# A change to a kernel

A Trainium2 kernel in raw Bass. Each change is traced through the code before it is run; then its result is given, and at the end why.

## The inputs

From the reference program:

~~~python
D_MODEL = 1024
BATCH = 1
SEQ = 256
DEPTH = 2
GRID_W = 64
CTX_LEN = 256
WIN_H = 8
WIN_W = 16
HD_A = 64
H_A = D_MODEL // 2 // HD_A
H_B = 4
DV_B = D_MODEL // 2 // H_B
DK_B = DV_B // 2
MLSTM_CHUNK = 64
HD_C = 128
H_C = D_MODEL // HD_C
KV_C = max(H_C // 4, 1)
Q_BLOCK = 128
ROPE_THETA = 10000.0
N_EXPERTS = 16
N_GROUPS = 4
EXP_PER_GROUP = N_EXPERTS // N_GROUPS
TOP_K = 2
D_FF_EXPERT = D_MODEL // 2
N_EVEN = (DEPTH + 1) // 2
N_ODD = DEPTH // 2
D_MIX = H_A * HD_A + H_B * DV_B
SIZES_EVEN = (H_A * HD_A, H_A * HD_A, H_A * HD_A,
              H_B * DK_B, H_B * DK_B, H_B * DV_B, H_B * DV_B, 4 * H_B)
D_IN_EVEN = sum(SIZES_EVEN)
SIZES_ODD = (H_C * HD_C, KV_C * HD_C, KV_C * HD_C)
D_IN_ODD = sum(SIZES_ODD)
EPS = 1e-6
NEG_BIG = -1e30
N_HEADS = 8
HEAD_DIM = 128
N_KV_HEADS = 2
ROPE_FRACTION_DIV = 4
ROPE_THETA_2 = 500000.0
IDX_HEADS = 8
IDX_DIM = 64
TOPK_MAX = 256
CONF_WIDTH = D_MODEL
CONF_KERNEL = 31
SC_WIDTH = D_MODEL
SC_KERNEL = 3
FFN_DIM = 2816
def setup_inputs(seed=0):
    out = dict(first_inputs(seed))
    for name, value in second_inputs(seed + 1).items():
        if name != "x":
            out[name + "_2"] = value
    return out
def setup_inputs(seed=0):
    import zlib
    import numpy as np
    out = dict(_drawn_inputs(seed))
    spreads = {}
    factors = {'na_q_norm_g': 8.0,
     'na_k_norm_g': 7.615,
     'na_rpb': 8.0,
     'gqa_q_norm_g': 5.25,
     'gqa_k_norm_g': 5.199,
     'q_norm_g_2': 5.98,
     'k_norm_g_2': 5.862,
     'conf_conv_b_2': 4.98,
     'conf_ln_b_2': 8.0,
     'ffn_conv_b_2': 4.958}
    for name, (base, spread) in spreads.items():
        noise = np.random.default_rng([zlib.crc32(name.encode()), seed]).standard_normal(out[name].shape)
        drawn = base * np.exp(spread * noise) if base else spread * noise
        out[name] = __import__('jax').numpy.asarray(drawn.astype(out[name].dtype))
    for name, factor in factors.items():
        out[name] = (out[name] * factor).astype(out[name].dtype)
    return out
~~~

## The kernel

This version passes the check below. Parts that the changes do not touch are left out, as marked.

~~~python
from contextlib import ExitStack
import numpy as np
import concourse.bass as bass
from concourse import mybir
F32 = mybir.dt.float32
BF16 = mybir.dt.bfloat16
ALU = mybir.AluOpType
ACT = mybir.ActivationFunctionType
AX = mybir.AxisListType.X
P = 128
D = 1024
KT = D // P
RING = 3
COLS = 512
# ... lines 15 to 18 left out
LT = S_LAT // P
# ... lines 20 to 26 left out
MQ, MK, MV, MO, MG = 1536, 1792, 2048, 2560, 3072
MQ0, MK0, MV0, MO0, MG0 = 0, MK - MQ, MV - MQ, MO - MQ, MG - MQ
H_C, KV_C, HD_C = 8, 2, 128
# ... lines 30 to 44 left out
        self.sem = sem
        self.n = 0
def build(nc, A, out):
    ctx = ExitStack()
    serial = [0]
    def sb(stack, name, shape, dt=F32):
        serial[0] += 1
        return stack.enter_context(nc.sbuf_tensor(name, shape, dt))
    def signal(name):
        return Signal(ctx.enter_context(nc.semaphore(name)))
    bank = [ctx.enter_context(nc.psum_tensor(f"bank{i}", [P, COLS], F32)) for i in range(8)]
    ring = [sb(ctx, f"ring{i}", [P, KT * COLS]) for i in range(RING)]
    x = sb(ctx, "x", [P, 4, D])
    hT = sb(ctx, "hT", [P, KT, 512])
# ... lines 59 to 77 left out
    mix_full, mix_kept = signal("mix_full"), signal("mix_kept")
# ... lines 79 to 81 left out
    block = ctx.enter_context(nc.Block())
    class Stage:
# ... lines 84 to 90 left out
            def _(eng):
                if before:
                    eng.wait_ge(stage_done.sem, before)
                fn(eng)
                eng.drain()
                eng.sem_inc(stage_done.sem, 1)
        def tensor(self, fn):
            self._run(block.tensor, fn)
        def vector(self, fn):
            self._run(block.vector, fn)
        def scalar(self, fn):
            self._run(block.scalar, fn)
        def gpsimd(self, fn):
            self._run(block.gpsimd, fn)
# ... lines 105 to 108 left out
    def stream(parts):
        n0 = chunks[0]
        @block.sync
        def _(sp):
            for j, pieces in enumerate(parts):
                n = n0 + j
                if n >= RING:
                    used, value = used_at[n - RING]
                    sp.wait_ge(used.sem, value)
                for off, src in pieces:
                    k, w = src.shape[1], src.shape[2]
                    if len(pieces) == 1:
                        dst = chunk(n)[:, 0:k * w].rearrange("p (k n) -> p k n", k=k)
                    else:
                        dst = chunk(n)[:, :].rearrange("p (k n) -> p k n", k=KT)[:, 0:k, off:off + w]
                    sp.dma_start(dst, src).then_inc(chunk_landed[n % RING].sem, 16)
                    chunk_landed[n % RING].n += 16
                landed_at[n] = chunk_landed[n % RING].n
# ... lines 127 to 129 left out
    used_at = {}
    def arrived(eng, n):
        eng.wait_ge(chunk_landed[n % RING].sem, landed_at[n])
    def rows(w):
        return w.rearrange("(t p) n -> p t n", p=P)
    silu_c = sb(ctx, "silu_c", [P, KT, 32])
    cond = sb(ctx, "cond_cols", [P, KT, 2])
    fold = sb(ctx, "fold_sb", [P, N_EXP])
    cond_of = fold[:, 0:2]
    router_w = sb(ctx, "router_w_sb", [P, KT, 32])
# ... lines 140 to 145 left out
    ml_gb = sb(ctx, "ml_gb", [P, 16])
    g_gain = sb(ctx, "g_gain", [P, 2, HD_C])
    g_rope = sb(ctx, "g_rope", [P, LT, 2, HD_C // 2])
    cond_landed, x_landed, params_landed = [signal(n) for n in ("cond_landed", "x_landed", "params_landed")]
    mod_params_landed = signal("mod_params_landed")
    bias_landed, second_landed, silu_ready = [signal(n) for n in ("bias_landed", "second_landed", "silu_ready")]
    def load(eng, sig, pairs):
        for dst, src in pairs:
            eng.dma_start(dst, src).then_inc(sig.sem, 16)
            sig.n += 16
    st = Stage()
    @st.scalar
    def _(act):
        load(act, cond_landed, [(cond[:, :, :], A["cond"]), (fold[:, :], A["fold"])])
        load(act, x_landed, [(x[:, CT:CT + LT, :], A["x"][0].rearrange("(m p) d -> p m d", p=P)),
                             (x[:, 0:CT, :], A["ctx"][0].rearrange("(m p) d -> p m d", p=P))])
        load(act, mod_params_landed,
             [(gcols[:, :, 0, :], A["norm_mix_cols"].rearrange("l p k -> p l k")),
              (gcols[:, :, 1, :], A["norm_ffn_cols"].rearrange("l p k -> p l k")),
              (bcols[:, :, :], A["ada_b_cols"].rearrange("l p k -> p l k"))])
    @st.gpsimd
    def _(pool):
        pool.memset(silu_c[:, :, :], 0.0)
        pool.memset(ident[:, :], 0.0)
        pool.memset(ones[:, :], 1.0)
        pool.memset(eps_col[:, :], EPS)
        pool.drain()
        pool.affine_select(out=ident[:, :], in_=ident[:, :], compare_op=ALU.not_equal, fill=1.0,
                           base=0, pattern=[[-1, P]], channel_multiplier=1)
# ... lines 175 to 177 left out
    ada_rows, ada_copied, ada_summed, ada_kept = [signal(f"ada_{n}") for n in ("rows", "copied", "summed", "kept")]
# ... lines 179 to 255 left out
    def begin():
        with ExitStack() as mem:
# ... lines 258 to 262 left out
            def _(sp):
                load(sp, params_landed,
                     [(router_w[:, :, :], A["router_w_wide"].rearrange("p (k n) -> p k n", k=KT)),
                      (router_b[:, :], A["router_b"].unsqueeze(0).to_broadcast([P, N_EXP])),
                      (na_gain[:, 0:1], A["na_q_gain"]), (na_gain[:, 1:2], A["na_k_gain"]), (na_window[:, :], A["window"]),
                      (ml_gb[:, :], A["mlstm_gate_b"].to_broadcast([P, 16])),
                      (g_gain[:, 0, :], A["gqa_q_norm_g"].to_broadcast([P, HD_C])),
                      (g_gain[:, 1, :], A["gqa_k_norm_g"].to_broadcast([P, HD_C])),
                      (g_rope[:, :, :, :], A["rope_grid"])])
# ... lines 272 to 294 left out
            def _(dve):
# ... lines 296 to 313 left out
                dve.wait_ge(params_landed.sem, params_landed.n)
# ... lines 315 to 351 left out
            def _(pe):
                for i in range(nt):
                    pe.wait_ge(rows_scaled.sem, r0 + i + 1)
                    for k in range(KT):
                        mm = pe.transpose(bank[2 * i + k // 4][:, (k % 4) * P:(k % 4 + 1) * P], xn[:, i, k * P:(k + 1) * P],
                                          ident[:, :])
                        if k % 4 == 3:
                            mm.then_inc(bank_full.sem, 1)
            @st.scalar
            def _(act):
                act.activation(stats[:, 1, roots], stats[:, 0, roots], ACT.Sqrt, scale=1.0 / D, bias=eps_col[:, :])\
                    .then_inc(act_out.sem, 1)
                for i, m in enumerate(tiles):
                    act.wait_ge(bank_full.sem, f0 + 2 * i + 1)
                    for k in range(4):
                        scale, shift = mods(m, k)
                        act.activation(hT[:, k, i * P:(i + 1) * P], bank[2 * i][:, k * P:(k + 1) * P], ACT.Identity,
                                       scale=scale, bias=shift)
# ... lines 370 to 389 left out
    def moe(l, tiles, gateb, extra, extra_free):
# ... lines 391 to 397 left out
        def sem(name):
            return ctx.enter_context(nc.semaphore(f"{name}{l}"))
        with ExitStack() as mem:
# ... lines 401 to 446 left out
            def _(sp):
                sp.wait_ge(stage_done.sem, extra_free)
                for j in range(N_BUF):
                    if j >= len(extra):
                        used, value = used_at[n0 + j - len(extra) - RING]
                        sp.wait_ge(used.sem, value)
                    load_weights(sp, j, slice(order[j][1], order[j][1] + 1))
# ... lines 454 to 634 left out
            def _(act):
                def finish(p, e):
# ... lines 637 to 639 left out
                    act.activation(ye[:, e % 2, 0:COLS], bank[6][:, :], ACT.Copy).then_inc(ye_ready, 1)
# ... lines 641 to 656 left out
                with act.Fori(0, n_passes(act)) as p:
                    for e in range(N_EXP + 1):
# ... lines 659 to 673 left out
                        if e < N_EXP:
                            act.wait_ge(up_done, p * 32 + (2 * e + 5))
                            act.wait_ge(hidden_turned, p * N_EXP + (e + 1))
                            act.activation(upped[:, 0:COLS], bank[2][:, :], ACT.Copy).then_inc(wide_kept, 1)
# ... lines 678 to 775 left out
    def moe_summed(l, tiles, gateb, extra, extra_free):
# ... lines 777 to 781 left out
        def sem(name):
            return ctx.enter_context(nc.semaphore(f"{name}{l}"))
        with ExitStack() as mem:
# ... lines 785 to 821 left out
            def _(sp):
                sp.wait_ge(stage_done.sem, extra_free)
                for j in range(N_BUF):
                    if j >= len(extra):
                        used, value = used_at[n0 + j - len(extra) - RING]
                        sp.wait_ge(used.sem, value)
                    load_weights(sp, j, slice(order[j][1], order[j][1] + 1))
# ... lines 829 to 1052 left out
            def _(act):
                def finish(p, e):
                    act.wait_ge(summed, p * 2 * N_EXP + (2 * e + 2))
                    if wide[e]:
                        act.wait_ge(down_done, p * parts[N_EXP] + (parts[e] + 5))
                        act.activation(ye[:, e % 2, 0:COLS], bank[6][:, :], ACT.Copy).then_inc(ye_ready, 1)
                    if rest[e]:
                        act.wait_ge(down_done, p * parts[N_EXP] + (parts[e + 1] + 4))
                        act.activation(ye[:, e % 2, COLS:], bank[7][:, 0:256], ACT.Copy).then_inc(ye_ready, 1)
                with act.Fori(0, n_passes(act)) as p:
                    for e in range(N_EXP + 1):
# ... lines 1064 to 1075 left out
                        if e < N_EXP and wide[e]:
                            act.wait_ge(up_done, p * 32 + (2 * e + 5))
                            act.wait_ge(hidden_turned, p * N_EXP + (e + 1))
                            act.activation(upped[:, 0:COLS], bank[2][:, :], ACT.Copy).then_inc(wide_kept, 1)
# ... lines 1080 to 1184 left out
    def route(l, mem, h_rows, h_stored, h_tok, rank, wgt, mine, placed, place_of, tables, iota, passes, nt, widths):
# ... lines 1186 to 1202 left out
        before = sb(mem, f"r_before{l}", [P, P])
# ... lines 1204 to 1257 left out
        def _(act):
            act.activation(warm[:, :], ones[:, 0:1], ACT.Sigmoid)
            act.wait_ge(bank_full.sem, f0 + LOGITS)
            act.activation(part[:, :], bank[0][:, 0:n_tok], ACT.Copy).then_inc(act_out.sem, 1)
            act.wait_ge(bank_full.sem, f0 + TURNED)
            act.activation(sc[:, :, :].rearrange("p m e -> p (m e)"), bank[1][:, 0:nt * N_EXP], ACT.Sigmoid)\
                .then_inc(act_out.sem, 1)
            for j in range(2 * nt):
                act.wait_ge(bank_full.sem, f0 + TURNED + j + 1)
                act.activation(h_tok[:, j // 2, (j % 2) * COLS:(j % 2 + 1) * COLS], bank[2 + j % 4][:, :], ACT.Copy)\
                    .then_inc(bank_free_act.sem, 1)
                if j % 2:
                    m = j // 2
                    act.wait_ge(bank_free_act.sem, b0 + j + 1)
                    act.dma_start(h_rows[m * P:(m + 1) * P, :], h_tok[:, m, :]).then_inc(h_stored, 16)
# ... lines 1273 to 1372 left out
    def even_mixer(gates, extra, extra_free):
        with ExitStack() as outer:
            early = sb(outer, "e_early", [P, 4 * H_B * (DV_B + 1) + 4 * H_B * DV_B])
            wo_landed = signal("wo_landed")
            heads_and_attention(gates, early, wo_landed, extra)
            extra_free[0] = stage_done.n
            project_even(gates, early, wo_landed)
    def heads_and_attention(gates, early, wo_landed, extra):
        with ExitStack() as mem:
            omix = extra[0][:, :].rearrange("p (i d) -> p i d", i=4)
            bias = extra[1][:, :].rearrange("p (t h s) -> p t h s", t=LT, h=H_A)
            va = extra[2][:, 0:2048].rearrange("p (i d) -> p i d", i=4)
            pT = extra[2][:, 2048:4096].rearrange("p (j d) -> p j d", j=4)
            qk = sb(mem, "e_qk", [P, 2, 4, 256])
# ... lines 1387 to 1389 left out
            mg = sb(mem, "e_mg", [P, 4, 16])
# ... lines 1391 to 1402 left out
            e_t = sb(mem, "e_e", [P, 2, 512])
# ... lines 1404 to 1406 left out
            part = e_t
            col = sb(mem, "e_col", [P, 4, 4])
            mqk = qk[:, :, :, :].rearrange("p b i c -> p (b i c)").rearrange("p (i c) -> p i c", i=4)
            rowI, rowF, rowM = e_t[0:8, 0, :], e_t[0:8, 1, :], pT[0:8, 0, :]
            gain, window = na_gain, na_window
            turned_tile = [1, 0, 3, 2]
            def sig(name):
# ... lines 1414 to 1422 stand in the diff
                sig(n) for n in ("max_full", "key_full", "exp_in", "exp_out", "weighed", "val_full", "val_kept")]
            hm_squared, hm_root, hm_ready = sig("hm_squared"), sig("hm_root"), sig("hm_ready")
            qk_squared, qk_root, qk_ready = heads_squared.sem, heads_root.sem, heads_ready.sem
# ... lines 1426 to 1441 stand in the diff
            rpb = A["na_rpb"]
            n_r, n_c = 15, 31
            loads = [(ng[:, :], A["mlstm_norm_g"].to_broadcast([P, H_B * DV_B]))]
# ... lines 1445 to 1451 left out
            loads += [(gates[0][:, g, s, :], A["ada_b"][0:1, p * D:(p + 1) * D].to_broadcast([P, D]))
                      for g, p in enumerate((2, 5)) for s in range(2)]
            loads += [(gates[1][:, g, 0, :], A["ada_b"][1:2, p * D:(p + 1) * D].to_broadcast([P, D]))
# ... lines 1455 to 1457 left out
            def take(name):
# ... lines 1459 to 1471 stand in the diff
            take("p2")
            rest.stream(1, 2)
            take("p3")
            @block.sync
            def _(sp):
                sp.wait_ge(val_full, 8)
                sp.wait_ge(hm_ready, 1)
                load(sp, wo_landed, [(early[:, 0:KT * COLS].rearrange("p (k n) -> p k n", k=KT),
                                      rows(A["even_w_out"][0])[:, :, 0:COLS])])
# ... lines 1481 to 1492 left out
            S, T, O = bank[2:4], bank[4:6], bank[6]
# ... lines 1494 to 1499 stand in the diff
                    for q in range(2):
                        for t in range(4):
                            dst = bank[2 + q][0:8, t * P:(t + 1) * P]
                            pe.matmul(dst, fw[:, t, q, :], ident[:, :], start=True, stop=False)
                            mm = pe.matmul(dst, bw[:, turned_tile[t], q, :], rev[:, :], start=False, stop=True)
                        mm.then_inc(prep_pe, 1)
                def slots_of_rows():
                    pe.wait_ge(prep_dve, ROWS_READY)
                    for t in range(4):
                        for q, r in enumerate((rowI, rowM, rowF)):
                            mm = pe.transpose(bank[4][:, (t * 3 + q) * 8:(t * 3 + q) * 8 + 8], r[:, t * P:(t + 1) * P],
                                              ident[0:8, 0:8])
                    mm.then_inc(prep_pe, 1)
                def columns_of_slots():
                    pe.wait_ge(prep_dve, SLOTS_READY)
                    for t in range(4):
                        mm = pe.matmul(bank[5][:, t * 24:(t + 1) * 24], rev[:, :],
                                       slotc[:, turned_tile[t], :, :].rearrange("p q r -> p (q r)"),
                                       start=True, stop=True)
# ... lines 1519 to 1525 stand in the diff
                    src = (0, 128, 256, 384)[b]
# ... lines 1527 to 1561 left out
                def turn_pair(p):
# ... lines 1563 to 1567 left out
                    for a in range(2):
                        for i in range(4):
                            mm = pe.transpose(T[a][:, i * P:(i + 1) * P], qk[:, p % 2, i, a * P:(a + 1) * P], ident[:, :])
# ... lines 1571 to 1616 left out
                def turn_out(n, k):
                    if n == 0:
                        pe.wait_ge(dense_kept, N_DENSE)
# ... lines 1620 to 1623 left out
                    if n >= 2:
                        pe.wait_ge(turned_kept, OTURN + n - 1)
# ... lines 1626 to 1631 stand in the diff
                        if g - at - 1 in rest.sums(f):
                            rest.add_up(pe, f, [g - at - 1])
                    for f, at in enumerate(products):
                        if g == at:
# ... lines 1636 to 1651 stand in the diff
                    if 1 <= n <= N_RUNS:
                        run_values(n - 1)
# ... lines 1654 to 1657 left out
                    if g > PAIR0 and (g - PAIR0 - 1) % 4 == 0 and (g - PAIR0 - 1) // 4 < 4:
                        turn_pair((g - PAIR0 - 1) // 4)
# ... lines 1660 to 1662 left out
                    if g < N_DENSE:
                        name, i = names[g // 4], g % 4
                        width = pieces[name][0]
# ... lines 1666 to 1671 left out
                        if g >= 2:
                            pe.wait_ge(dense_kept, g - 1)
# ... lines 1674 to 1679 stand in the diff
                        turn_probs(s - 1)
                    if 2 <= s <= N_STEPS + 1:
                        values(s - 2)
                    if g < N_DENSE:
                        for k in range(4, KT):
                            mm = pe.matmul(DENSE[g % 2][:, 0:width], hT[:, k, i * P:(i + 1) * P], wt[:, k, 0:width],
                                           start=False, stop=(k == KT - 1))
                        mm.then_inc(dense_full, 1)
                    for k in oturns.get(g, []):
# ... lines 1689 to 1691 left out
            def _(act):
                def keep(g):
# ... lines 1694 to 1702 stand in the diff
                    elif name == "o":
                        ins = act.activation(mo[:, i, :], b[:, :], ACT.Sigmoid)
                    else:
                        p = int(name[1])
                        act.activation(qk[:, p % 2, i, :], b[:, 0:256], ACT.Copy)
                        ins = act.activation(va[:, i, p * P:(p + 1) * P], b[:, 256:384], ACT.Copy)
                    ins.then_inc(dense_kept, 1)
                def turned_mlstm(b):
                    act.wait_ge(turned_full, b + 1)
                    dst = (mqT if b < 2 else mkT)[:, b % 2, :]
                    act.activation(dst, bank[2 + b][:, :], ACT.Copy, scale=DK_B ** -0.5 if b < 2 else 1.0)\
                        .then_inc(turned_kept, 1)
                def run(n):
                    for j in range(4):
# ... lines 1717 to 1719 left out
                        act.activation(e_t[:, q % 2, cols], e_t[:, q % 2, cols], ACT.Exp, scale=-1.0).then_inc(exp_out, 1)
# ... lines 1721 to 1735 left out
                def store(s):
                    p, m = s // 4, s % 4
                    act.wait_ge(o_full, s + 1)
                    for a in range(2):
                        c0 = (2 * p + a) * HD_A
                        ins = act.activation(omix[:, m, c0:c0 + HD_A], O[:, a * HD_A:(a + 1) * HD_A], ACT.Copy,
                                             scale=col[:, 3, 2 * (s % 2) + a:2 * (s % 2) + a + 1])
                    ins.then_inc(o_kept, 1)
# ... lines 1744 to 1749 stand in the diff
                for g in range(N_SLOTS):
                    if 1 <= g <= N_DENSE:
                        keep(g - 1)
# ... lines 1753 to 1769 stand in the diff
                    if g >= PAIR0 and (g - PAIR0) % 4 == 0 and (g - PAIR0) // 4 < 4:
                        act.wait_ge(qk_squared, (g - PAIR0) // 4 + 1)
                        act.activation(stats[:, 1, 0:16], stats[:, 0, 0:16], ACT.Sqrt, scale=1.0 / HD_A,
                                       bias=eps_col[:, :]).then_inc(qk_root, 1)
                    if g == PAIR0 + 1:
# ... lines 1775 to 1777 left out
                    if g > PAIR0 and (g - PAIR0 - 1) % 4 == 0 and (g - PAIR0 - 1) // 4 < 4:
                        turned_pair((g - PAIR0 - 1) // 4)
# ... lines 1780 to 1784 left out
                    for k in oturns.get(g, []):
                        turned_out(n_out, k)
                        n_out += 1
# ... lines 1788 to 1795 stand in the diff
                    dve.tensor_scalar(t1[:, :, :], mg[:, :, :], -1.0, None, ALU.mult)
                    dve.drain()
                    dve.tensor_tensor(t1[:, :, :], t1[:, :, :], mg[:, :, :], ALU.max).then_inc(prep_dve, 1)
                    dve.wait_ge(prep_act, G_LOG)
                    for dst, c in ((fw[:, :, 1, 0:4], 4), (bw[:, :, 1, 4:8], 12)):
                        dve.scalar_tensor_tensor(dst, mg[:, :, c:c + 4], 0.0, t1[:, :, c:c + 4], ALU.min, ALU.subtract)
                    dve.tensor_copy(fw[:, :, 0, 0:4], mg[:, :, 0:4])
                    dve.tensor_copy(bw[:, :, 0, 4:8], mg[:, :, 8:12]).then_inc(prep_dve, 1)
                def scan_rows():
                    dve.wait_ge(prep_pe, ROWS_FULL)
                    dve.tensor_copy(rowF, bank[3][0:8, :])
                    dve.memset(rowM, 1.0)
                    dve.drain()
                    dve.tensor_tensor_scan(rowI, rowM, rowF, 0.0, ALU.mult, ALU.add)
                    dve.drain()
                    dve.tensor_copy(rowF, rowI)
                    dve.tensor_tensor(rowI, bank[2][0:8, :], rowI, ALU.subtract)
                    dve.drain()
                    dve.tensor_tensor_scan(rowM, rowI, rowI, -BIG, ALU.max, ALU.max)
                    dve.drain()
                    dve.tensor_tensor(rowF, rowF, rowM, ALU.add).then_inc(prep_dve, 1)
                def take_slots():
                    dve.wait_ge(prep_pe, SLOTS_FULL)
# ... lines 1819 to 1822 left out
                def take_columns():
                    dve.wait_ge(prep_pe, BACK_FULL)
# ... lines 1825 to 1828 left out
                def weigh(n, j):
# ... lines 1830 to 1832 left out
                    dve.scalar_tensor_tensor(e_t[:, q % 2, cols], MAX[:, cols], colc[:, j, 0, r * 4 + h:r * 4 + h + 1],
                                             cap_of(r, j).rearrange("p b c -> p (b c)"), ALU.subtract, ALU.max)\
                        .then_inc(exp_in, 1)
                def apply(n, j):
# ... lines 1837 to 1842 left out
                    dve.tensor_tensor(pT[:, j, cols], KEYS[q % 3][:, cols], e_t[:, q % 2, cols], ALU.mult)\
                        .then_inc(weighed, 1)
                    dve.drain()
                def finish(n):
                    h, r = runs[n]
                    dve.wait_ge(val_full, n + 1)
                    if n == 0:
                        dve.wait_ge(prep_act, FLOORED)
# ... lines 1851 to 1880 left out
                def scale_mlstm():
# ... lines 1882 to 1884 left out
                    for i in range(4):
                        v = omix[:, i, 512:1024].rearrange("p (n d) -> p n d", d=DV_B)
                        r = stats[:, 2, 16 + 4 * i:20 + 4 * i].unsqueeze(2).to_broadcast([P, 4, DV_B])
# ... lines 1888 to 1891 left out
                    dve.drain()
                    for i in range(4):
# ... lines 1894 to 1900 stand in the diff
                    dve.drain()
                    dve.tensor_reduce(stats[:, 0, 0:16], s3, AX, ALU.add).then_inc(qk_squared, 1)
# ... lines 1903 to 1905 left out
                    dve.tensor_tensor(v, v, stats[:, 2, 0:16].unsqueeze(2).to_broadcast([P, 16, HD_A]), ALU.mult)\
# ... lines 1907 to 1924 left out
                def add_window(t):
                    if t == 0:
                        dve.wait_ge(bias_landed.sem, bias_landed.n)
                    for h in range(H_A):
                        v = bias[:, t, h, :].rearrange("p (r c) -> p r c", c=GRID_W)
                        ins = dve.tensor_tensor(v, v, window[:, :].unsqueeze(1).to_broadcast([P, ROWS, GRID_W]), ALU.add)
# ... lines 1931 to 1946 stand in the diff
                    if 0 <= n < N_RUNS:
                        dve.wait_ge(max_full, n + 1)
# ... lines 1949 to 1955 left out
                    if g >= PAIR0 and (g - PAIR0) % 4 == 0 and (g - PAIR0) // 4 < 4:
                        norm_pair((g - PAIR0) // 4)
# ... lines 1958 to 1961 left out
                    for f, at in enumerate(products):
# ... lines 1963 to 1966 left out
                    if g == PAIR0:
                        norm_mlstm()
                    if g == PAIR0 + 1:
# ... lines 1970 to 1992 left out
            for sig_of, n in ((mix_full, N_DENSE), (mix_kept, N_DENSE), (turns_full, OTURN + 8), (turns_kept, OTURN + 8),
                              (heads_squared, 4), (heads_root, 4), (heads_ready, 4)):
                sig_of.n += n
    def project_even(gates, early, wo_landed):
        with ExitStack() as mem:
            tmp = sb(mem, "po_even", [P, 2, COLS])
            part = sb(mem, "po_part", [P, 4, COLS])
            late = sb(mem, "po_w", [P, KT * COLS])
            junk = sb(mem, "po_junk", [P, D])
            N_T = 8
            po_full, po_kept = [ctx.enter_context(nc.semaphore(n)) for n in ("po_full", "po_kept")]
            wt = [b[:, 0:KT * COLS].rearrange("p (k n) -> p k n", k=KT) for b in (early, late)]
            at = [1, 2, 3, 4, 5, 6, 7, 9, 10, 11, 12, 13]
            second = Modulation([(1, c) for c in (0, 1, 2, 3, 6, 7, 8, 9, 4, 5, 10, 11)],
                                [part[:, b, :] for b in range(4)], gates, [4, 5], [6, 7])
            allocated = stage_done.n
            second.stream(0, 3)
            @block.sync
            def _(sp):
                sp.wait_ge(stage_done.sem, allocated)
                load(sp, wo_landed, [(wt[1], rows(A["even_w_out"][0])[:, :, COLS:2 * COLS])])
# ... lines 2014 to 2016 left out
            def _(pe):
                for half in range(2 * N_T):
# ... lines 2019 to 2025 left out
                            second.product(pe, f)
                    if half % 8 == 0:
                        pe.wait_ge(wo_landed.sem, 16 * (c + 1))
                    if lo == 0 and t >= 4:
                        pe.wait_ge(po_kept, t - 3)
                    for j in range(4):
                        k = (lo + j + 4) % KT
                        mm = pe.matmul(bank[t % 4][:, :], hT[:, k, m * P:(m + 1) * P], wt[c][:, k, :],
                                       start=(lo + j == 0), stop=(lo + j == KT - 1))
                    if lo:
                        mm.then_inc(po_full, 1)
            @st.scalar
            def _(act):
                for half in range(2 * N_T + 1):
                    for f, a in enumerate(at):
                        if half == a:
                            second.copy(act, f)
                    if half >= 11 and half % 2 or half == 2 * N_T:
                        m = (half - 10) // 2
                        act.wait_ge(po_kept, 5 + m)
                        act.drain()
                        square(act, m, junk[:, :])
            @st.vector
            def _(dve):
                for half in range(2 * N_T):
                    t = half // 2
                    c, m = t // 4, t % 4
                    for f, a in enumerate(at):
                        if half == a + 2:
                            second.keep(dve, f, [0])
                    if half % 2:
                        cols = slice(c * COLS, (c + 1) * COLS)
                        dve.wait_ge(po_full, t + 1)
                        dve.drain()
                        dve.tensor_tensor(tmp[:, t % 2, :], bank[t % 4][:, :], gates[0][:, 0, int(m < CT), cols], ALU.mult)
                        dve.drain()
                        dve.tensor_tensor(x[:, m, cols], tmp[:, t % 2, :], x[:, m, cols], ALU.add).then_inc(po_kept, 1)
            st.end()
    def odd_mixer(gates):
        with ExitStack() as mem:
            nq = H_C * HD_C
            q = sb(mem, "gq", [P, LT, nq])
# ... lines 2068 to 2078 left out
            def sig(name):
                return ctx.enter_context(nc.semaphore(f"g_{name}"))
            dense_full, dense_kept, turned_full, turned_kept = mix_full.sem, mix_kept.sem, turns_full.sem, turns_kept.sem
            df0, dk0, tf0, tk0 = mix_full.n, mix_kept.n, turns_full.n, turns_kept.n
# ... lines 2083 to 2094 left out
            w, wo = rows(A["odd_w_in"][0]), rows(A["odd_w_out"][0])
            pieces = {"kv": w[:, :, nq:nq + COLS], "q0": w[:, :, 0:COLS], "q1": w[:, :, COLS:2 * COLS]}
            number = {}
            for name in ("kv", "q0", "q1"):
                number[name] = chunks[0]
                used_at[chunks[0]] = (Signal(dense_full), df0 + last_use[name])
                stream([[(0, pieces[name])]])
# ... lines 2102 to 2111 left out
            def _(pe):
                def dense(g, k_range):
                    name, m = tiles_of[g]
                    tile = m if name == "kv" else CT + m
                    if k_range[0] == 0:
                        arrived(pe, number[name])
                        if g >= 2:
                            pe.wait_ge(dense_kept, dk0 + g - 1)
# ... lines 2120 to 2164 left out
                def out_share(s):
                    i, h = units[s]
                    if s == 0:
                        pe.wait_ge(dense_kept, dk0 + N_DENSE)
# ... lines 2169 to 2198 left out
            def _(act):
                def keep(g):
# ... lines 2201 to 2203 left out
                    act.activation(dst, DENSE[g % 2][:, :], ACT.Copy).then_inc(dense_kept, 1)
# ... lines 2205 to 2216 left out
                def kept_keys():
                    for g in range(KV_C):
                        act.wait_ge(turned_full, tf0 + g + 1)
                        act.activation(kT[:, g, :], bank[6 + g][:, :], ACT.Copy).then_inc(turned_kept, 1)
# ... lines 2221 to 2230 left out
                def store(s):
                    i, h = units[s]
                    act.wait_ge(o_full, o0 + s + 1)
                    act.activation(oT[:, h, i, :], O[:, 0:P], ACT.Copy).then_inc(o_kept, 1)
                for g in range(LAST_DENSE):
                    keep(g)
                    act.wait_ge(dense_kept, dk0 + g + 1)
# ... lines 2238 to 2247 left out
                for s in range(N_U + 2):
# ... lines 2249 to 2254 left out
                    if s == 1:
                        keep(LAST_DENSE)
                        act.wait_ge(dense_kept, dk0 + N_DENSE)
# ... lines 2258 to 2375 left out
        before = stage_done.n
        def issue():
            @block.sync
            def _(sp):
                sp.wait_ge(stage_done.sem, before)
                load(sp, second_landed, loads)
        small["issue"] = issue
    def hybrid_layers(spare):
        PAD = 32
# ... lines 2385 to 2426 left out
        def sig(name):
            return ctx.enter_context(nc.semaphore(f"y_{name}"))
# ... lines 2429 to 2529 left out
        def _(pe):
# ... lines 2531 to 2575 left out
            def products(l, s, moving, beside=None, first_wait=None):
# ... lines 2577 to 2740 left out
        def _(act):
# ... lines 2742 to 2773 left out
            def turned(l, t):
                sources, dst = turned_outputs(t)
                act.wait_ge(turned_full, 8 * l + t + 1)
                act.activation(dst, bank[4 + t % 4][:, 0:len(sources) * S_LAT].rearrange("p (a t) -> p a t", t=S_LAT),
                               ACT.Copy).then_inc(turned_kept, 1)
# ... lines 2779 to 2785 left out
            def attention_step(l, s):
# ... lines 2787 to 2791 left out
                if s >= 2:
# ... lines 2793 to 2795 left out
                    act.activation(oT(head)[:, i * P:(i + 1) * P], O[:, 0:P], ACT.Copy).then_inc(o_kept, 1)
# ... lines 2797 to 2825 left out
            for l in range(2):
# ... lines 2827 to 2852 left out
                for c in range(11):
                    up(l, c)
                    if l == 1 and c == 2:
                        for q in range(4):
                            act.wait_ge(back_full, bf0 + q + 1)
                            act.activation(x[:, CT + q // 2, (q % 2) * COLS:(q % 2 + 1) * COLS], bank[4 + q][:, :],
                                           ACT.Copy).then_inc(back_kept, 1)
# ... lines 2860 to 2863 left out
        def _(dve):
# ... lines 2865 to 2908 left out
            def prepare_heads(l):
                gain = small[l]["gain"]
                qk = [qkv[:, i, 0:1280].rearrange("p (n d) -> p n d", d=HD_C) for i in range(LT)]
# ... lines 2912 to 2934 left out
            def keep(l, s):
# ... lines 2936 to 2941 left out
                dst, pad = (glu, PAD) if kind == "a" else (cx, 2)
# ... lines 2943 to 3158 left out
        def _(sp):
            for c in range(2):
                for i in range(LT):
                    sp.wait_ge(out_ready, or0 + 2 * c + i + 1)
                    sp.dma_start(out[0, i * P:(i + 1) * P, c * COLS:(c + 1) * COLS],
                                 x[:, CT + i, c * COLS:(c + 1) * COLS]).then_inc(out_landed, 16)
            sp.wait_ge(out_landed, ol0 + 64)
    def first_layer(l, gates, extra):
# ... lines 3167 to 3170 left out
        else:
            even_mixer(gates, extra, extra_free)
        tiles = list(range(4)) if l == 0 else [2, 3]
        modulated(modc[l], 1, tiles)
        (moe, moe_summed)[l](l, tiles, gates[l], extra, extra_free[0])
    def chunk_buffers(mem, l):
        return [sb(mem, f"extra{l}_{i}", [P, KT * COLS]) for i in range(EXTRA)]
# ... lines 3178 to 3189 left out
def constants():
    c = {}
    qc, kc = np.arange(GRID_W)[:, None], np.arange(GRID_W)[None, :]
    start = np.clip(qc - 8, 0, GRID_W - 16)
    win = np.where((kc >= start) & (kc < start + 16), 0.0, -BIG).astype(np.float32)
    c["window"] = np.concatenate([win[::-1], win[::-1]])
    t = np.arange(S_LAT)
    inv = (10000.0 ** (-np.arange(32, dtype=np.float32) / np.float32(32))).astype(np.float32)
    ang = np.concatenate([(t // GRID_W).astype(np.float32)[:, None] * inv,
                          (t % GRID_W).astype(np.float32)[:, None] * inv], axis=-1).astype(np.float32)
    def table(a):
        cs = np.stack([np.cos(a), np.sin(a)], axis=1).astype(np.float32)
        return np.ascontiguousarray(cs.reshape(LT, P, 2, -1).transpose(1, 0, 2, 3))
    c["rope_grid"] = table(ang)
    for name, rot in (("rope_seq", 32), ("rope_idx", 16)):
        inv = np.power(np.float32(500000.0), -np.arange(0, rot, 2, dtype=np.float32) / np.float32(rot))
        c[name] = table(t.astype(np.float32)[:, None] * inv.astype(np.float32)[None, :])
    mask = np.where(t[None, :] <= t[:, None], 0.0, -BIG).astype(np.float32)
    c["causal"] = np.ascontiguousarray(mask.reshape(LT, P, S_LAT).transpose(1, 0, 2))
    return c
def layouts(i):
    a = {n: i[n] for n in ("x", "ctx", "ada_w", "ada_b", "even_w_in", "even_w_out", "na_rpb", "mlstm_gate_b",
# ... lines 3212 to 3214 left out
    def cols(v):
        return v.reshape(v.shape[0], -1, P).transpose(0, 2, 1)
    def taps(v):
        return v.reshape(v.shape[0], v.shape[1], -1, P).transpose(0, 3, 2, 1)
# ... lines 3219 to 3224 stand in the diff
    a["norm1_cols"], a["norm2_cols"] = cols(i["norm1_g_2"]), cols(i["norm2_g_2"])
    a["na_q_gain"] = np.tile(i["na_q_norm_g"][0], 2)[:, None]
    a["na_k_gain"] = np.tile(i["na_k_norm_g"][0], 2)[:, None]
# ... lines 3228 to 3231 left out
    return {n: np.ascontiguousarray(v) for n, v in a.items()}
def kernel(**inputs):
# ... lines 3234 to 3236 left out
    arrays, A = {}, {}
    for name, a in layouts({n: np.asarray(v) for n, v in inputs.items()}).items():
        arrays[f"in_{name}"] = a
        A[name] = nc.dram_tensor(f"in_{name}", a.shape, mybir.dt.from_np(a.dtype), kind="ExternalInput").ap()
    out = nc.dram_tensor("out_x", (1, S_LAT, D), F32, kind="ExternalOutput").ap()
    build(nc, A, out)
    r = run_bass_kernel_spmd(nc, [arrays], core_ids=[0])
    return r.results[0]["out_x"]
~~~

## The check

Each version is built for the chip and then run in the instruction-level simulator with its race detector on. The run must end, and the outputs must be finite and agree with the reference within bounds. A version can fail by a data race, a semaphore race, a deadlock, NaN or inf, wrong values, a read of memory that it has not written, or a refusal by the build. The simulator fills memory that was never written with NaN and refuses most reads of bytes that still belong to an earlier tile.

## Change 1, to the kernel above

~~~diff
--- before.py
+++ after.py
@@ -1414,9 +1414,11 @@
                 return ctx.enter_context(nc.semaphore(f"e_{name}"))
             dense_full, dense_kept = mix_full.sem, mix_kept.sem
             prep_pe, prep_dve, prep_act = sig("prep_pe"), sig("prep_dve"), sig("prep_act")
-            ROWS_FULL, SLOTS_FULL, BACK_FULL = 2, 3, 4
+            G_ROWS, G_FOLDED, ROWS_FULL, SLOTS_FULL, BACK_FULL = 1, 2, 4, 5, 6
             G_ABS, G_SPLIT, ROWS_READY, SLOTS_READY, COLS_READY = 1, 2, 3, 4, 5
-            G_LOG, FLOORED = 1, 2
+            G_KEPT, G_LOG, FLOORED = 1, 2, 3
+            gates_w = extra[0][:, 2048:2048 + KT * 32].rearrange("p (k n) -> p k n", k=KT)
+            gate_rows = e_t[:, 0, :]
             turned_full, turned_kept = turns_full.sem, turns_kept.sem
             NTURN, OTURN = 4, 12
             max_full, key_full, exp_in, exp_out, weighed, val_full, val_kept = [
@@ -1426,16 +1428,16 @@
             steps_of = (scores_ready, max_ready, probs_ready, turned_ready, probsT_ready, pv_ready, head_stored)
             s_full, s_max, s_exp, t_full, t_kept, o_full, o_kept = [s.sem for s in steps_of]
             masks_made, biased = sig("masks_made"), sig("biased")
-            names = ["g", "qk", "v", "o", "p0", "p1", "p2", "p3"]
+            names = ["qk", "v", "o", "p0", "p1", "p2", "p3"]
             N_DENSE = 4 * len(names)
-            RUN0, PAIR0 = 12, 20
+            RUN0, PAIR0 = 8, 16
             N_RUNS, N_STEPS = 8, 16
             S0 = PAIR0 + 2
-            products = [22, 25, 29, 31, 33, 35, 37, 40]
-            oturns = {33: [4, 5], 34: [6, 7], 36: [0], 37: [1], 38: [2], 41: [3]}
-            N_SLOTS = 43
+            products = [18, 21, 25, 27, 29, 31, 33, 36]
+            oturns = {29: [4, 5], 30: [6, 7], 32: [0], 33: [1], 34: [2], 37: [3]}
+            N_SLOTS = 39
             w = rows(A["even_w_in"][0])
-            pieces = {"g": (16, [(0, w[:, :, MG:MG + 16])]), "qk": (COLS, [(0, w[:, :, MQ:MQ + COLS])]),
+            pieces = {"qk": (COLS, [(0, w[:, :, MQ:MQ + COLS])]),
                       "v": (COLS, [(0, w[:, :, MV:MV + COLS])]), "o": (COLS, [(0, w[:, :, MO:MO + COLS])])}
             for p in range(4):
                 pieces[f"p{p}"] = (384, [(P * j, w[:, :, a + P * p:a + P * (p + 1)]) for j, a in enumerate((AQ, AK, AV))])
@@ -1459,13 +1461,16 @@
                 number[name] = chunks[0]
                 used_at[chunks[0]] = (Signal(dense_full), 4 * names.index(name) + 4)
                 stream([pieces[name][1]])
-            for name in names[:3]:
+            @block.sync
+            def _(sp):
+                load(sp, params_landed, [(gates_w, A["gates_w_wide"].rearrange("p (k n) -> p k n", k=KT))])
+            for name in names[:2]:
                 take(name)
             @block.sync
             def _(sp):
                 sp.wait_ge(stage_done.sem, allocated)
                 load(sp, bias_landed, loads)
-            for name in names[3:6]:
+            for name in names[2:5]:
                 take(name)
             rest = Modulation([(0, c) for c in range(4, 12)], [part[:, b, :] for b in range(2)], gates, [7], [7])
             rest.stream(0, 1)
@@ -1494,6 +1499,18 @@
             st = Stage()
             @st.tensor
             def _(pe):
+                def gates_product():
+                    pe.wait_ge(params_landed.sem, params_landed.n)
+                    for k in range(KT):
+                        g = 32 * (k % 4)
+                        mm = pe.matmul(bank[6][g:g + 32, :], gates_w[:, k, :], hT[:, k, :], start=(k < 4), stop=(k >= 4))
+                    mm.then_inc(prep_pe, 1)
+                def fold_gates():
+                    pe.wait_ge(prep_act, G_KEPT)
+                    for t in range(4):
+                        mm = pe.matmul(bank[7][:, t * 16:(t + 1) * 16], gate_rows[:, t * P:(t + 1) * P], fold[:, :],
+                                       start=True, stop=True)
+                    mm.then_inc(prep_pe, 1)
                 def rows_of_gates():
                     pe.wait_ge(masks_made, 1)
                     pe.wait_ge(prep_dve, G_SPLIT)
@@ -1519,7 +1536,7 @@
                     mm.then_inc(prep_pe, 1)
                 def turn_mlstm(b):
                     if b == 0:
-                        pe.wait_ge(dense_kept, 8)
+                        pe.wait_ge(dense_kept, 4)
                         pe.wait_ge(prep_dve, ROWS_READY)
                     if b == 2:
                         pe.wait_ge(prep_dve, COLS_READY)
@@ -1626,6 +1643,7 @@
                     for i in range(4):
                         mm = pe.transpose(bank[n % 2][:, i * P:(i + 1) * P], omix[:, i, k * P:(k + 1) * P], ident[:, :])
                     mm.then_inc(turned_full, 1)
+                gates_product()
                 n_out = 0
                 for g in range(N_SLOTS):
                     for f, at in enumerate(products):
@@ -1636,16 +1654,16 @@
                             if f == 0:
                                 pe.wait_ge(val_kept, N_RUNS)
                             rest.product(pe, f)
+                    if g == 2:
+                        rows_of_gates()
+                    if g == 4:
+                        slots_of_rows()
+                    if g == 5:
+                        columns_of_slots()
                     if g == 6:
-                        rows_of_gates()
-                    if g == 8:
-                        slots_of_rows()
-                    if g == 9:
-                        columns_of_slots()
-                    if g == 10:
                         turn_mlstm(0)
                         turn_mlstm(1)
-                    if g == 11:
+                    if g == 7:
                         turn_mlstm(2)
                         turn_mlstm(3)
                     n = g - RUN0
@@ -1674,6 +1692,8 @@
                         for k in range(4):
                             pe.matmul(DENSE[g % 2][:, 0:width], hT[:, k, i * P:(i + 1) * P], wt[:, k, 0:width],
                                       start=(k == 0), stop=False)
+                    if g == 0:
+                        fold_gates()
                     if 0 <= n < N_RUNS:
                         run_keys(n, 3)
                     if 1 <= s <= N_STEPS:
@@ -1694,9 +1714,7 @@
                     name, i = names[g // 4], g % 4
                     b = DENSE[g % 2]
                     act.wait_ge(dense_full, g + 1)
-                    if name == "g":
-                        ins = act.activation(mg[:, i, :], b[:, 0:16], ACT.Copy)
-                    elif name == "qk":
+                    if name == "qk":
                         ins = act.activation(mqk[:, i, :], b[:, :], ACT.Copy)
                     elif name == "v":
                         ins = act.activation(vaug[:, i, :, 0:DV_B], b[:, :].rearrange("p (h d) -> p h d", d=DV_B), ACT.Copy)
@@ -1744,6 +1762,8 @@
                 def turned_out(n, k):
                     act.wait_ge(turned_full, OTURN + n + 1)
                     act.activation(hT[:, k, :], bank[n % 2][:, :], ACT.Copy).then_inc(turned_kept, 1)
+                act.wait_ge(prep_pe, G_ROWS)
+                act.activation(gate_rows, bank[6][:, :], ACT.Copy).then_inc(prep_act, 1)
                 act.mul(gain[:, 0:1], gain[:, 0:1], HD_A ** -0.5)
                 act.drain()
                 n_out = 0
@@ -1753,17 +1773,17 @@
                     for f, at in enumerate(products):
                         if g == at:
                             rest.copy(act, f)
-                    if g == 4:
+                    if g == 0:
                         act.wait_ge(prep_dve, G_ABS)
                         act.activation(t1[:, :, :], t1[:, :, :], ACT.Exp, scale=-1.0)
                         act.drain()
                         act.activation(t1[:, :, :], t1[:, :, :], ACT.Ln, bias=1.0).then_inc(prep_act, 1)
-                    if g == 9:
+                    if g == 5:
                         act.wait_ge(prep_dve, COLS_READY)
                         act.activation(colc[:, :, 2, :], colc[:, :, 2, :], ACT.Exp).then_inc(prep_act, 1)
-                    if g in (10, 11):
-                        turned_mlstm(2 * (g - 10))
-                        turned_mlstm(2 * (g - 10) + 1)
+                    if g in (6, 7):
+                        turned_mlstm(2 * (g - 6))
+                        turned_mlstm(2 * (g - 6) + 1)
                     n = g - RUN0
                     if 0 <= n < N_RUNS:
                         run(n)
@@ -1788,8 +1808,9 @@
             @st.vector
             def _(dve):
                 def split_gates():
-                    dve.wait_ge(dense_kept, 4)
-                    dve.tensor_tensor(mg[:, :, :], mg[:, :, :], ml_gb[:, :].unsqueeze(1).to_broadcast([P, 4, 16]), ALU.add)
+                    dve.wait_ge(prep_pe, G_FOLDED)
+                    dve.tensor_tensor(mg[:, :, :], bank[7][:, 0:64].rearrange("p (t c) -> p t c", t=4),
+                                      ml_gb[:, :].unsqueeze(1).to_broadcast([P, 4, 16]), ALU.add)
                     dve.memset(fw[:, :, :, :], 0.0)
                     dve.memset(bw[:, :, :, :], 0.0)
                     dve.drain()
@@ -1894,7 +1915,7 @@
                         ins = dve.tensor_tensor(omix[:, i, 512:1024], omix[:, i, 512:1024], mo[:, i, :], ALU.mult)
                     ins.then_inc(hm_ready, 1)
                 def norm_pair(p):
-                    dve.wait_ge(dense_kept, 4 * (5 + p))
+                    dve.wait_ge(dense_kept, 4 * (4 + p))
                     v = qk[:, p % 2, :, :].rearrange("p i (n d) -> p (i n) d", d=HD_A)
                     s3 = sq[:, :].rearrange("p (n d) -> p n d", d=HD_A)
                     dve.tensor_tensor(s3, v, v, ALU.mult)
@@ -1931,16 +1952,16 @@
                     if t == LT - 1:
                         ins.then_inc(biased, 1)
                 for g in range(N_SLOTS):
+                    if g == 0:
+                        split_gates()
+                    if g == 2:
+                        scan_rows()
                     if g == 4:
-                        split_gates()
-                    if g == 6:
-                        scan_rows()
-                    if g == 8:
                         take_slots()
-                    if g == 9:
+                    if g == 5:
                         take_columns()
-                    if g in (10, 11):
-                        add_window(g - 10)
+                    if g in (6, 7):
+                        add_window(g - 6)
                     n = g - RUN0
                     if 1 <= n <= N_RUNS:
                         finish(n - 1)
@@ -3219,6 +3240,8 @@
     a["fold"] = np.tile(np.eye(32, N_EXP, dtype=np.float32), (4, 1))
     a["router_w_wide"] = np.pad(i["router_w"], ((0, 0), (0, 32 - N_EXP))).reshape(KT, P, 32)\
         .transpose(1, 0, 2).reshape(P, KT * 32)
+    a["gates_w_wide"] = np.pad(i["even_w_in"][0][:, MG:MG + 16], ((0, 0), (0, 16))).reshape(KT, P, 32)\
+        .transpose(1, 0, 2).reshape(P, KT * 32)
     a["ada_b_cols"] = cols(i["ada_b"].reshape(2, 6, D)[:, [0, 1, 3, 4]].reshape(2, 4 * D))
     a["cond"] = np.stack([i["c"][0].reshape(KT, P).T, i["c_ctx"].reshape(KT, P).T], axis=-1)
     a["norm_mix_cols"], a["norm_ffn_cols"] = cols(i["norm_mix_g"]), cols(i["norm_ffn_g"])
~~~

### Trace

1. The hunks in order.
- Hunk 1 renumbers `prep_pe` and `prep_act`, and adds `gates_w` (`extra[0]` columns 2048:2304) and `gate_rows` (`e_t[:, 0, :]`).
- Hunk 2 drops "g" from `names`. `RUN0`, `PAIR0`, `products`, `oturns` and `N_SLOTS` fall by 4.
- Hunk 3 adds a sync load of `gates_w` on `params_landed` and shifts the `take` slices.
- Hunk 4 adds `gates_product` (bank 6) and `fold_gates` (bank 7).
- Hunk 5 lowers `turn_mlstm`'s wait to 4.
- Hunks 6 to 8 call the new products and move the gate steps on PE by 4.
- Hunks 9 to 11 drop ACT's gate copy, add the copy of bank 6, and move the gate steps on ACT.
- Hunks 12 to 14 make DVE read bank 7, lower `norm_pair`'s wait, and move its gate steps.
- Hunk 15 adds the host array `gates_w_wide`.

2. Values. `gates_w_wide` takes 16 gate columns padded to 32, laid out [P, 8*32] with k outer. `gates_w[:, k, :]` is therefore rows k*128.. of the weight. `gates_product` writes partitions 32*(k%4) for k=0..7. At k=0..3 start is true, each in its own quadrant; k=4..7 accumulate onto quadrants 0..3. The Trainium skill's PSUM page says that a first matmul clears only the bank times the quadrants it writes, so k=1 does not clear quadrant 0's bits. After k=7 all 128 rows of bank 6 are written, the padded rows with zeros. ACT's 128-partition read finds no unwritten row.

3. The fold. `fold` is four stacked `eye(32, 16)`. With lhsT `gate_rows[:, t*P:(t+1)*P]` [128,128] and rhs [128,16], the result is [tokens,16], the sum of the four quadrants. t=0 fills columns 0:16 and t=3 fills 48:64 of bank 7. Each start clears bits but not data, and no later t adds to an earlier range. DVE reads `bank[7][:, 0:64]` as [P,4,16] and adds `ml_gb`, which is what `mg` held. It has only one PSUM input, so it is legal.

4. Does the count on `prep_pe` hold? `gates_product` gives 1, fold 2, `rows_of_gates` (two q trips) 3 and 4, slots 5, columns 6. These are `ROWS_FULL` 4, `SLOTS_FULL` 5 and `BACK_FULL` 6. On `prep_act` the copy gives 1, Ln 2, the colc Exp 3, matching `G_KEPT`, `G_LOG` and `FLOORED`. `prep_dve` has the same increments as before.

5. Is there a wait cycle at slot 0? PE runs the product with only `params_landed` to wait for. ACT waits for `G_ROWS`, copies and reaches 1. PE does half of dense 0, waits for `G_KEPT`, folds to 2, then finishes dense 0. DVE waits for 2, splits and raises `G_ABS`. ACT at g=0 waits for it, computes Ln, and DVE continues to `G_SPLIT`. ACT then enters g=1 and keeps dense 0. PE at g=2 waits for `G_SPLIT`, which is raised in DVE's slot 0. Nothing in this chain needs a later dense tile. The fold sits between two halves of a group in a DENSE bank, but it writes bank 7 and clears no bits there. DENSE's definition is not printed.

6. Banks. PE's product in bank 6 starts after the stage wait on `stage_done`, before which each engine drained, so earlier readers of bank 6 are done. PE writes 6, then 7 after `G_KEPT`. Its next gate write waits for `G_SPLIT`, after DVE's read of bank 7. Run keys and sums come at g>=8, past that wait. `turn_mlstm` at g=6 needs `ROWS_READY` for banks 2 and 3, and at g=7 `COLS_READY` for banks 4 and 5, as printed.

7. `e_t` reuse. `gate_rows` covers all partitions of slot 0. DVE writes `rowI` and `rowF` only after `ROWS_FULL`=4, and PE's fold read is before increment 2. ACT's `e_t` Exp in `run` comes later still.

8. Dense counts. qk is g 0..3, v 4..7, o 8..11, p0 12..15. `turn_mlstm(0)` needs qk kept: 4. `norm_pair(0)` at slot 16 waits for 16, and ACT's keep(15) is at slot 16. `norm_pair(3)` waits for 28 = `N_DENSE`, and keep(27) is at g=28 = PAIR0+12. The last product at 36 and the last oturn at 37 fit in `N_SLOTS` 39. v is first used by `run_values(0)` at g=9. ACT's keep(7) in slot 8 precedes its `run(0)` Exp, the same relative offset as before. Streams: names[:2] is qk, v; names[2:5] is o, p0, p1; then p2 and p3. All seven are taken. `mix_kept.n` grows by `N_DENSE`, so the odd mixer's bases follow.

9. `params_landed`. `begin` issues nine loads, 144; the new one makes 160, and PE waits for 160, so both the weights and all parameters have landed. Could `begin`'s DVE wait for 144 be met by the tenth DMA's early increments? The DMA page warns that two DMAs in flight on one semaphore can do so. The tenth has no printed wait of its own. Both sets come from the sync queue, though, and `wo_landed` shows a like pattern: its second load waits only for `stage_done`, while PE waits for `16 * (c + 1)`. This tells only that the check lets such a same-queue pair through. It leaves a real risk on the chip, and some in the check.

10. Who owned `extra[0]` columns 2048:2304 before? The load comes ahead of `sp.wait_ge(stage_done.sem, allocated)`, which guards the bias loads into `extra[1]` and others. If `begin`'s freed scratch lay under those columns, the DMA would race with it. `modulated`'s scratch comes after `extra` is allocated, since `first_layer` receives `extra`, so it lies elsewhere. The order of `begin()` and `chunk_buffers`, and the size of `begin`'s scratch, are left out. The offset 2048 instead of 0 would clear a scratch of up to 8 KiB. No printed line shows an overlap.

11. Later writers of those columns: `omix[:, 2, 0:256]` is written by `store` for m=2, whose steps start at S0=18 and follow dense products issued after `gates_product` on PE. `finish` writes columns 512 and up of each row. PE read the weights before its `prep_pe` increment 1, which ACT waited for before any store.

12. Weighing. Values, counts, banks and dense indices all agree. The riskiest new access is the unguarded DMA into `gates_w`; its read is closed by `pe.wait_ge(params_landed.sem, params_landed.n)`, but its write against earlier owners rests on unprinted allocation. A data race there is the main alternative, and the shared `params_landed` count the second. The forecast is a pass with moderate confidence.

Verdict before the run: it passes the check (chance of passing: 62 in 100).

### Result

The version failed with a semaphore race.

~~~text
SemaphoreRace: DVE (I-172) waits for semaphore $126 params_landed >= 144, which can be met by SP (I-88) (incremented it to 16), SP (I-89) (incremented it to 32), SP (I-90) (incremented it to 48), SP (I-91) (incremented it to 64), SP (I-92) (incremented it to 80), SP (I-93) (incremented it to 96), SP (I-94) (incremented it to 112), SP (I-95) (incremented it to 128), SP (I-96) (incremented it to 144) and also by SP (I-89) (incremented it to 32), SP (I-90) (incremented it to 48), SP (I-91) (incremented it to 64), SP (I-92) (incremented it to 80), SP (I-93) (incremented it to 96), SP (I-94) (incremented it to 112), SP (I-95) (incremented it to 128), SP (I-96) (incremented it to 144), SP (I-278) (incremented it to 160): on hardware the wait may pass after either.
~~~

## Trying a fix

Step 9 found it: nothing orders the increment of I-278, the tenth load on `params_landed`, after DVE's 144 wait (I-172) or the nine counted increments. Hunk 3's load needs the `allocated` wait, which likely covers `begin`; step 10's write gains it too, and no semaphore is added.

~~~diff
--- before.py
+++ after.py
@@ -1464,4 +1464,5 @@
             @block.sync
             def _(sp):
+                sp.wait_ge(stage_done.sem, allocated)
                 load(sp, params_landed, [(gates_w, A["gates_w_wide"].rearrange("p (k n) -> p k n", k=KT))])
             for name in names[:2]:
~~~

Every engine raises `stage_done` after its drain, so the tenth load would start once DVE's wait for 144 has passed, and PE's wait for 160 still needs all ten. The line that sets `allocated` is left out; the bias loads use it to guard scratch of this mixer, so it likely covers `begin`. The sync queue now waits before the `qk` stream, which earlier stages do not need. A race in the moved banks could still show. Chance of passing: 80 in 100.

The patched version passed the check.

The run confirms that the added `sp.wait_ge(stage_done.sem, allocated)` puts the tenth increment after DVE's wait; that `allocated` covers `begin` was a guess at a left-out line. It was not run on a chip. It over-orders: `qk`, `v` and the gate load now wait for earlier stages, an overlap given up. "Every engine raises `stage_done`" is false: `_run` serves `tensor`, `vector`, `scalar` and `gpsimd`, not `@block.sync`.

## Why change 1 failed

Before change 1 all nine loads were needed to reach the count, so nothing else could meet the wait. An added increment is safe when it is ordered after the wait, or after the increments that the wait counts. The Trainium skill's DMA page denies that a shared queue gives this order; the patched version supplies the first kind.

On a chip, DVE could pass while part of a parameter tile is stale, if the tenth DMA is issued before the nine land. The page reports such stale reads measured on trn2. No printed wait excludes it; not run on a chip. PE's wait for 160 was sound, since it needs all ten.

The trace in hindsight. Step 9 went wrong in its weighing. It formed the right sum, 144 against 160, cited the page's warning, then set it against "Both sets come from the sync queue" and a `wo_landed` that "shows a like pattern". DMAs of one queue may complete in another order than that of their issue, since each may be spread over several engines. The analogy was also untested: the first `wo_landed` load sits in `heads_and_attention` and the second waits for `stage_done` at `allocated`, taken in `project_even`, after the stage in between. PE's printed wait for the first 16, `16 * (c + 1)` with c = 0, stands in `project_even`'s own stage, so it cannot come before that `stage_done` value. Whether a line left out shows the first load landed before the second is issued was not known, so the pair could not serve as evidence. The new load has no wait of its own printed at all.

Step 12 then ranked the doubtful DMA into `extra[0]` as the main alternative and this count second. The printed lines were enough to suspect the count first: nine pairs in `begin`'s `load`, DVE's wait, and a tenth `load` on the same name. The data race raised in step 10 was not reported. The patched version orders that write as well, so its pass does not tell whether the write was safe without the wait.

To carry over. When a change adds an increment, such as a DMA's, to a semaphore that already has waiters, look at every wait that does not count it and find what orders the new increment after that wait, or after the increments that the wait counts; a shared DMA queue is no such order.
